# A change to a kernel

A Trainium2 kernel in Tile. Each change is traced through the code before it is run; then its result is given, and at the end why.

## The inputs

From the reference program:

~~~python
D_MODEL = 2048
BATCH = 1
SEQ = 256
DEPTH = 1
GRID_W = 64
GM_GROUPS = 8
GM_HEAD = 128
GM_WIDTH = GM_GROUPS * GM_HEAD
CHUNK = 128
NA_HEADS = 16
NA_HEAD_DIM = 64
NA_WIDTH = NA_HEADS * NA_HEAD_DIM
NA_KR = 8
NA_KC = 16
N_BRANCH = 2
IN_COLS = 2 * GM_WIDTH + 3 * NA_WIDTH + N_BRANCH * D_MODEL
D_FF = 5504
CONV_W = 3
RMS_EPS = 1e-6
LN_EPS = 1e-5
NEG_INF = -1e30
kernel_name = "hybrid_gmlp_natten_convffn_encoder"
_drawn_inputs = setup_inputs
def setup_inputs(seed: int = 0) -> dict:
    key = jax.random.key(seed)
    ks = jax.random.split(key, 17)
    f32 = jnp.float32
    n = lambda k, s: jax.random.normal(k, s, f32)
    return {
        "x": n(ks[0], (BATCH, SEQ, D_MODEL)),
        "norm_mix": 1.0 + 0.1 * n(ks[1], (DEPTH, D_MODEL)),
        "w_in": n(ks[2], (DEPTH, D_MODEL, IN_COLS)) * D_MODEL ** -0.5,
        "gm_ln_g": 1.0 + 0.1 * n(ks[3], (DEPTH, GM_WIDTH)),
        "gm_ln_b": 0.01 * n(ks[4], (DEPTH, GM_WIDTH)),
        "gm_w_s": n(ks[5], (DEPTH, GM_GROUPS, CHUNK, CHUNK)) * CHUNK ** -0.5,
        "gm_b_s": 1.0 + 0.1 * n(ks[6], (DEPTH, GM_GROUPS, CHUNK)),
        "na_rpb": 0.5 * n(ks[7], (DEPTH, NA_HEADS, 2 * NA_KR - 1, 2 * NA_KC - 1)),
        "w_branch": n(ks[8], (DEPTH, GM_WIDTH + NA_WIDTH, D_MODEL)) * GM_WIDTH ** -0.5,
        "w_out": n(ks[9], (DEPTH, D_MODEL, D_MODEL)) * D_MODEL ** -0.5,
        "norm_ffn": 1.0 + 0.1 * n(ks[10], (DEPTH, D_MODEL)),
        "w_up": n(ks[11], (DEPTH, D_MODEL, 2 * D_FF)) * D_MODEL ** -0.5,
        "conv_k": n(ks[12], (DEPTH, CONV_W, 2 * D_FF)) * CONV_W ** -0.5,
        "conv_b": 0.01 * n(ks[13], (DEPTH, 2 * D_FF)),
        "w_down": n(ks[14], (DEPTH, D_FF, D_MODEL)) * D_FF ** -0.5,
        "norm_final": 1.0 + 0.1 * n(ks[15], (D_MODEL,)),
    }
def setup_inputs(seed=0):
    import zlib
    import numpy as np
    out = dict(_drawn_inputs(seed))
    spreads = {}
    factors = {'gm_ln_b': 8.0, 'conv_b': 8.0}
    for name, (base, spread) in spreads.items():
        noise = np.random.default_rng([zlib.crc32(name.encode()), seed]).standard_normal(out[name].shape)
        drawn = base * np.exp(spread * noise) if base else spread * noise
        out[name] = __import__('jax').numpy.asarray(drawn.astype(out[name].dtype))
    for name, factor in factors.items():
        out[name] = (out[name] * factor).astype(out[name].dtype)
    return out
~~~

## The kernel

This version passes the check below. Parts that the changes do not touch are left out, as marked.

~~~python
from contextlib import ExitStack
import concourse.bass as bass
import concourse.tile as tile
from concourse import mybir
from concourse._compat import with_exitstack
from concourse.masks import make_identity
F32 = mybir.dt.float32
BF16 = mybir.dt.bfloat16
F32R = mybir.dt.float32r
AF = mybir.ActivationFunctionType
OP = mybir.AluOpType
AX = mybir.AxisListType
PSUM = bass.MemoryType.PSUM
T = 256
D = 2048
NT = T // 128
KD = D // 128
GMW = 1024
GMG = 8
HEADS = 16
NAW = 1024
DFF = 5504
NF = DFF // 128
IN_COLS = 2 * GMW + 3 * NAW + 2 * D
U0, V0, Q0, K0, VA0, GA0, GB0 = 0, 1024, 2048, 3072, 4096, 5120, 7168
RPB_R, RPB_C = 15, 31
NEG = -1e30
ROWS = T // 64
NBLK = 4
WIN = 32
WIN0 = (0, 8, 24, 32)
HPG = 4
RUN = (ROWS - 1) * RPB_C + WIN
RMS_EPS = 1e-6
LN_EPS = 1e-5
LOAD_AHEAD = 5
SPLIT_AHEAD = 3
WAKE = 9
V_QUADS, V_ORDER = ((5,), (0, 1, 6, 7, 8, 9, 10, 11, 12, 13, 2, 3, 4, 5, 14, 15))
VA_QUADS, VA_ORDER = ((2, 4, 6), (6, 7, 0, 1, 2, 3, 10, 11, 4, 5, 14, 15, 12, 13, 8, 9))
X_TURN = ((0, 0), (3, 1), (4, 2), (5, 3), (1, 4), (2, 5), (6, 6), (7, 9))
SPLIT_TO = (2, 4, 4, 7, 8, 8, 11, 12, 12)
STATS_AT, NORM_AT, LN_AT, LATE_AT, ATTN_AT = ((7, 8, 10, 11, 13, 14, 15, 16), 17, 31, 33, 2)
LOAD_ROWS, LOAD_WS, LOAD_LN, LOAD_LATE = ((8, 11, 14, 17), 30, (24, 26, 28), 20)
GELU_AT = (21, 18)
X_SUMS = ((1, 5, 6), (2, 12, 13), (6, 18, 19))
GATE_KEPT, GATE_MADE = (1, 2, 6), (0, 3, 4)
GATE_QUADS = ((0, 1, 2, 4, 5, 6),) * 2
GATE_ORDER = ((2, 3, 0, 1, 4, 5, 10, 11, 12, 13, 6, 7, 8, 9, 14, 15), (8, 9, 6, 7, 12, 13, 14, 15, 2, 3, 0, 1, 4, 5, 10, 11))
GATE_SPLIT = ({0: (2, 4, 3), 3: (1, 2, 1)}, {3: (2, 2, 2), 0: (4, 2, 1)})
GATE_TILES = (0, 1, 2, 0, 1, 2, 2, 1, 0)
GATE_FIRST = (40, (44, 46, 48, 48), (49, 51))
GATE_JOB = (3, (6, 6, 7, 7), (9, 12))
# ... lines 54 to 67 stand in the diff
DOWN_QUADS = (DOWN_PAIRS, (2, 4, 5, 6, 8, 9, 10, 12, 13, 14, 16, 17, 18))
DOWN_SPLIT = (6, 10, 14, 18)
DOWN_JOBS = ((1, 3), (5, 7), (9, 11), (13, 17))
FIN_AT = 36
@with_exitstack
def trunk_kernel(ctx, tc, x, x_t, vecs, w_in, ln_g, ln_b, w_st, b_s, rpb, w_branch, w_out, w_up, w_down,
                 norm_final, out):
    nc = tc.nc
    ctx.enter_context(tc.manual_schedule())
    def pool(name, side="left", bufs=1, space=None):
        kw = {} if space is None else {"space": space}
        st = ExitStack()
        p = st.enter_context(tc.tile_pool(name=name, bufs=bufs, side=side, reuse_waits="tile", **kw))
        return p, st
    def keep(name, side="left", bufs=1, space=None):
        p, st = pool(name, side, bufs, space)
        ctx.push(st)
        return p
    psum = keep("psum", bufs=8, space=PSUM)
    const = keep("const")
    wpool = keep("weights")
    tmp = keep("tmp")
    hpool = keep("hT")
    turns, turns_st = pool("turns")
    turns = {"p": turns}
    ypool, y_st = pool("yT", "right")
    junk = tmp.tile([128, 512], F32, name="junk")
    def bank():
        return psum.tile([128, 512], F32, name="bank")
    pieces = []
    def plan(src, row0, nk, blocks):
        first = len(pieces)
        for k in range(0, nk, 2):
            pieces.append((src, row0 + k * 128, min(2, nk - k), blocks, 128 * src.shape[-1]))
        return first
    def plan_wide(src, row0, order, c0):
        first = len(pieces)
        for k in order:
            pieces.append((src, row0 + k * 128, 2, (c0, 512, 1, 0), 512))
        return first
    raw, split_t = {}, {}
    whole, units, halved = {}, {}, set()
    n_loaded = [0]
    n_split = [0]
    def load_to(n):
        while n_loaded[0] < min(n, len(pieces)):
            i = n_loaded[0]
            n_loaded[0] += 1
            if i in preload:
                for f in preload[i]:
                    f()
            src, r0, kn, (c0, cn, nb, cs), step = pieces[i]
            if i in halved:
                kn = 1
            w = wpool.tile([128, 2, 512], F32, name="wraw", bufs=LOAD_AHEAD)
            ld = src.shape[-1]
            if i == 0:
                for k in range(kn):
                    nc.sync.dma_start(w[:, k, :cn], src[r0:r0 + 128, c0 + k * step:c0 + k * step + cn])
            elif nb == 1:
                nc.sync.dma_start(
                    w[:, :kn, :cn],
                    bass.AP(tensor=src.tensor, offset=src.offset + r0 * ld + c0,
                            ap=[[ld, 128], [step, kn], [1, cn]]))
            else:
                for b in range(nb):
                    nc.sync.dma_start(
                        w[:, :kn, b * cn:(b + 1) * cn],
                        bass.AP(tensor=src.tensor, offset=src.offset + r0 * ld + c0 + b * cs,
                                ap=[[ld, 128], [step, kn], [1, cn]]))
            raw[i] = w
            if i in whole:
                whole[i] = w
    def split_to(n):
        while n_split[0] < min(n, len(pieces)):
            i = n_split[0]
            n_split[0] += 1
            src, r0, kn, (c0, cn, nb, cs), step = pieces[i]
            w = raw.pop(i)
            h = wpool.tile([128, 2, 512], F32R, name="whi", bufs=SPLIT_AHEAD + 1)
# ... lines 148 to 187 left out
    def spread_products(g, ps, i, h, l):
        kind, n0, nk, m, acts, done = g
        k0 = 2 * (i - n0)
        def high(k):
            for b, p in enumerate(ps):
                nc.tensor.matmul(p, h[:, k - k0, b * 128:(b + 1) * 128], acts(k), start=k == 0, stop=k == nk - 1)
        def low(k):
            for b, p in enumerate(ps):
# ... lines 196 to 221 left out
    def run_group(g, by_block=0):
# ... lines 223 to 226 left out
        for i in range(n0, n1 - by_block):
# ... lines 228 to 231 left out
            if kind == "ws":
                spread_products(g, ps, i, h, l)
                continue
# ... lines 235 to 245 left out
    def wide(src, row0, order, c0, acts, quads, room, done, sums=None, stored=None, split=None, late=False, lead=4, behind=()):
        n0 = plan_wide(src, row0, order, c0)
        boxes = {}
        for q in quads:
# ... lines 250 to 259 left out
            if ready:
# ... lines 261 to 263 left out
                continue
# ... lines 265 to 271 left out
    def sum_acts_at(i, j, box, pair, room, name, early=False):
        at(i, lambda: act_sums(pair(), box, room, early))
# ... lines 274 to 295 left out
    def turned_sums(q, box):
        f, w = mg["f", q], out_sums_room("f", F32)
# ... lines 298 to 331 left out
    def run_wide(g, tail=0):
# ... lines 333 to 348 left out
        for i in range(n0, n1 - tail):
# ... lines 350 to 357 left out
            if q not in quads:
# ... lines 359 to 361 left out
                continue
            st, sp = q == quads[0], q == quads[-1]
            k, k1 = order[2 * q:2 * q + 2]
            if r == 0:
# ... lines 366 to 373 left out
                continue
# ... lines 375 to 597 left out
    at_pool = {}
    def ev_va_sums(P, i):
        def go():
            va = at_pool["va"] = [first_room(n, F32) for n in ("t13", "t24")]
            at_pool["va4"] = [[v[:, c] for c in range(2)] for v in va]
            post_sums(P, at_pool["va4"], junk)
        at(i + 1, go)
    def ev_va(ps, i):
        add_sums(ps, at_pool["va4"])
        va = at_pool["va"]
# ... lines 608 to 610 left out
        def windows(r):
            for b in range(NBLK):
                c0 = (r % 2) * 64 + WIN0[b]
                nc.gpsimd.dma_start(at_pool["v"][r * WIN:(r + 1) * WIN, b, :],
# ... lines 615 to 623 left out
    def ev_qk(j):
        def done(ps, i):
            a = turns["p"].tile([128, 4, T], F32, name="tk")
            for n, p in enumerate(ps):
                nc.scalar.activation(a[:, n], p[:, T:], AF.Copy)
                nc.vector.tensor_add(a[:, n], p[:, :T], a[:, n])
            def spread():
                rb = st1["rb"]
                q = at_pool["p"].tile([128, 2, T], F32, name="qp")
# ... lines 633 to 636 left out
                at_pool["qk", j] = (q, a)
# ... lines 638 to 640 left out
    def bias_start(i, g):
        A = at_pool["p"]
# ... lines 643 to 652 left out
        def keep_window(b):
            t, half = divmod(b, 2)
            own = slice(half * 64, (half + 1) * 64)
            bias = at_pool["bias", g][own, t]
# ... lines 657 to 673 left out
        def mask(t):
            if t == 0:
                at_pool["bias", g] = A.tile([128, NT, HPG, 128], F32, name="bias")
# ... lines 677 to 682 left out
    def attend(j, i):
        A = at_pool["p"]
        box = {}
        last = HEADS // 4 - 1
        def scores():
            q, a = at_pool.pop(("qk", j))
# ... lines 689 to 700 left out
            bias = at_pool["bias", j].rearrange("p t (s m) n -> p s t (m n)", s=2)
# ... lines 702 to 729 left out
        def apply():
            pT = box["pT"]
            pp = bank()
            for m in range(2):
                for b in range(NBLK):
                    for s in range(2):
                        h, q = 4 * j + 2 * m + s, (b % 2) * 64
                        nc.tensor.matmul(pp[s * 64:(s + 1) * 64, m * T + b * 64:m * T + (b + 1) * 64],
                                         at_pool["v"][:, b, h * 64:(h + 1) * 64],
                                         pT[:, 4 * s + 2 * (b // 2) + m, q:q + 64],
                                         start=True, stop=True, skip_group_check=True)
            at_pool["done"] = at_pool.get("done", 0) + 2
            for m in range(2):
                y, v = yT[GMG + 2 * j + m], packed(pp[:, m * T:(m + 1) * T])
                nc.scalar.activation(in_blocks(y[:, 0, :]), v, AF.Copy)
                nc.vector.tensor_sub(in_blocks(y[:, 1, :]), v, in_blocks(y[:, 0, :]).bitcast(F32))
        def point():
            if j > 1:
                at_pool["apply", j - 2]()
            if j:
                at_pool["turn", j - 1]()
            scores()
        def behind():
            at_pool["apply", j - 1]()
            turn()
        at_pool["turn", j], at_pool["apply", j] = turn, apply
        at(i, point)
        for n in range(2):
            at(i + 1 + n, lambda n=n: soft(range(4 * n, 4 * n + 4)))
            at(i + 4 + n, lambda n=n: weigh(range(4 * n, 4 * n + 4)))
        if j == last:
            at(i + 7, behind)
            at(i + 11, apply)
    mg = {}
    def gate_tile(br):
        mg["t", br] = mg["p"].tile([128, NT, 1024], F32, name=f"g{br}")
    def ev_gate(br, j):
        def done(ps, i):
            if j == 0:
                gate_tile(br)
            g = mg[br, j] = mg["t", br][:, :, j * 512:(j + 1) * 512]
            for t in range(NT):
                nc.scalar.activation(g[:, t, :], ps[t], AF.Sigmoid, scale=st1["r"][:, t:t + 1])
        return done
    def ev_gate_sums(br):
        def done(P, i):
            def go():
                gate_tile(br)
                mg["x", br] = [[mg["t", br][:, t, c * 512:(c + 1) * 512] for c in range(2)] for t in range(NT)]
                post_sums(P, mg["x", br], junk)
            at(i + 1, go)
        return done
    def ev_gate_wide(br):
        def done(ps, i):
            g = mg["t", br]
            add_sums(ps, mg["x", br])
            def sigmoid():
                for t in range(NT):
                    nc.scalar.activation(g[:, t, :], g[:, t, :], AF.Sigmoid, scale=st1["r"][:, t:t + 1])
            at(i + 1, sigmoid)
            for c in range(2):
                mg[br, 2 + c] = g[:, :, c * 512:(c + 1) * 512]
        return done
    def ev_branch(br, j):
        def done(ps, i):
            g = mg[br, j]
            for t in range(NT):
                nc.vector.tensor_mul(g[:, t, :], ps[t], g[:, t, :])
            if br == 1:
                both = [g[:, t, :] for t in range(NT)]
                if j == 1:
                    both = [room_f(2 + t) for t in range(NT)]
                mg["both", j] = both
                for t in range(NT):
                    nc.vector.tensor_add(both[t], g[:, t, :], mg[0, j][:, t, :])
                at(i + 1 if j == 3 else g_m2[0][1] + TURN_LATE if j == 1 else i + 2, lambda: turn_m(j))
        return done
    def open_m(half):
        p, mg["m_st", half] = pool(f"mT{half}")
        for c in range(half * 4, half * 4 + 4):
            mg["mT"] += new_pair(p, f"m{c}")
            mg["pairs"].append(pair_of[p, f"m{c}"])
# ... lines 812 to 818 stand in the diff
        ps = [bank() for _ in range(2)]
        for k2, p in enumerate(ps):
            for kk in range(2):
                c = k2 * 2 + kk
                for t in range(NT):
                    nc.tensor.transpose(p[:, kk * T + t * 128:kk * T + (t + 1) * 128],
                                        g[t][:, c * 128:(c + 1) * 128], ident)
        for k2, p in enumerate(ps):
            k = j * 4 + k2 * 2
            if k // 2 in OUT_PAIRS:
                nc.scalar.activation(room_f(k // 2), p, AF.Copy)
            split_pair(p, mg["mT"][k:k + 2], None)
    rs = {}
    def ev_sums(j, room):
        def done(P, i):
            x2 = rs["x2"]
            p1, p5, p6, p7 = P
            x11, x12, x21, x22 = (x2[:, t, c * 512:(c + 1) * 512] for t in range(2) for c in (j, j + 1))
            m = {}
            def first_half():
                ab, cd = room("t13", F32), room("t24", F32)
                m["v"], m["u3"], m["w"] = cd[:, 0], cd[:, 1], ab[:, 0]
                nc.scalar.activation(ab[:, 0], p1, AF.Copy)
                nc.vector.tensor_add(x11, p1, x11)
                nc.vector.tensor_sub(ab[:, 1], ab[:, 0], p6)
                nc.vector.tensor_add(m["v"], p5, ab[:, 1])
                nc.vector.tensor_add(m["u3"], p7, ab[:, 1])
                nc.vector.tensor_add(m["w"], p5, m["u3"])
            def second_half():
                nc.vector.tensor_sub(x12, x12, m["v"])
                nc.vector.tensor_add(x21, x21, m["u3"])
                nc.vector.tensor_sub(x22, x22, m["w"])
            at(i + 1, first_half)
            at(i + 2, second_half)
        return done
    def load_residual(j):
        nc.gpsimd.dma_start(rs["x2"][:, :, j * 512:(j + 1) * 512],
                            bass.AP(tensor=x.tensor, offset=x.offset + j * 512,
                                    ap=[[D, 128], [128 * D, NT], [1, 512]]))
    def ev_out(g):
        def done(ps, i):
            x2 = rs["x2"]
            for t in range(NT):
                for c in range(2):
                    v = x2[:, t, (2 * g + c) * 512:(2 * g + c + 1) * 512]
                    nc.vector.tensor_add(v, ps[t][c], v)
            def squares(j):
                for t in range(NT):
                    nc.scalar.activation(junk, x2[:, t, j * 512:(j + 1) * 512], AF.Square,
                                         accum_out=rs["ss"][:, t, j:j + 1])
            for c in range(2):
                at(i + TURN_X2[g] + c, lambda j=2 * g + c: turn_x2(j))
                at(i + 3 + c, lambda j=2 * g + c: squares(j))
            if g == 1:
                at(i + 5, norm2)
        return done
    def norm2():
        s = const.tile([128, NT], F32, name="ss2")
        nc.vector.tensor_reduce(s, rs["ss"], axis=AX.X, op=OP.add)
        r = rstd("n2", s, D, RMS_EPS)
        at(cur[0] + 3, lambda: rs.__setitem__("rb", bcast_cols(r)))
    def turn_x2(j):
        x2 = rs["x2"]
        for k2 in range(2):
            p = bank()
            for kk in range(2):
                c = j * 4 + k2 * 2 + kk
                for t in range(NT):
                    nc.tensor.transpose(p[:, kk * T + t * 128:kk * T + (t + 1) * 128],
                                        x2[:, t, c * 128:(c + 1) * 128], ident)
            k = j * 4 + k2 * 2
            rs["h", k], rs["h", k + 1] = new_pair(hpool, f"h{k // 2}")
            split_pair(p, (rs["h", k], rs["h", k + 1]), gffn[:, k:k + 2])
    ff = {}
    def ev_up(f0, nb):
        def done(ps, i):
            n = nb
            a = []
            own = {}
            for p in ps:
# ... lines 899 to 943 left out
        nc.scalar.activation(junk, columns_of(t, j) if v is None else v, AF.Square, accum_out=fin["ss"][:, t, j:j + 1])
# ... lines 945 to 1021 left out
    w_br, w_o, w_u, w_d = w_branch[0], w_out[0], w_up[0], w_down[0]
# ... lines 1023 to 1037 left out
    for n, (q, i, j) in enumerate(X_SUMS):
        sum_acts_at(i, j, first_sums[2 * q], lambda q=q: q,
                    lambda name, dt, i=i: first_room("s2" if name == "f" and i < 16 else name, dt), f"s{n}", True)
    g_u = [stationary(w_in2, 0, KD, U0 + j * 512, 512, 1, 0, xt, ev_u(j)) for j in range(2)]
    def g_qk(j):
        return stationary(w_in2, 0, KD, Q0 + j * 256, 256, 2, K0 - Q0, xt, ev_qk(j))
    def g_gate(br, j):
        return natural(w_in2, 0, KD, (GA0, GB0)[br] + j * 512, 512, xt, ev_gate(br, j))
    def g_branch(br, j):
        return natural(w_br, br * 1024, 8, j * 512, 512, lambda k: yT[br * 8 + k], ev_branch(br, j))
    g_at = [g_qk(0), g_gate(0, 0), g_qk(1), g_gate(1, 0), g_qk(2), g_gate(0, 1), g_qk(3), g_gate(1, 1),
            g_branch(0, 0), g_branch(0, 1)]
    g_m = [g_branch(1, 0), g_branch(1, 1)]
    m_sums = {2 * q: {} for q in OUT_PAIRS}
    g_kept, x_kept = {}, {}
    gate_turn, gate_held = [0], {}
    def split_read(kept, g, tile_of, queue=nc.gpsimd):
        def read(pair, box, n):
            u = box.setdefault("u", [])
            u.append([tile_of(pair, p + n) for p in "hl"])
            for t, src in zip(u[-1], kept[pair, g][n]):
                queue.dma_start(t.bitcast(F32), src)
            if len(u) == 2:
                split_sums(box, u)
        return read
    def kept_sums(pair, box):
        held = [s for p, s in gate_held.values() if p == pair]
        if held:
            box["s"] = held[0]
            return
        n = GATE_TILES[gate_turn[0]]
        gate_turn[0] += 1
        o = sums_room(f"s{n}", F32R)
        nc.sync.dma_start(o.bitcast(F32), x_kept[pair])
        box["s"] = sums_of(o)
        gate_held[n] = pair, box["s"]
    g_gw = [wide(w_in2, 0, GATE_ORDER[br], (GA0, GB0)[br] + 1024, xt, GATE_QUADS[br], sums_room,
                 (ev_gate_sums(br), ev_gate_wide(br)), stored=kept_sums, lead=(2, 4)[br], behind=((), (0,))[br],
                 split=(GATE_SPLIT[br], split_read(g_kept, br, lambda pair, name: sums_room("k" + name, F32R), nc.sync)))
            for br in range(2)]
    g_m2 = [g_branch(br, j) for j in (2, 3) for br in range(2)]
    out_room = {n: f"h{m}" for m, n in enumerate(("s0", "s1", "s2", "s3", "h13", "l13", "h24", "l24"))}
    def out_sums_room(name, dt):
        if name in ("s0", "s1", "s2", "s3"):
            return hpool.tile([128, 2, 512], dt, name=out_room[name])
        return sums_room("l24" if name == "f" else name, dt)
    def split_ahead(src, kept, room, high, queue, pair, g, c0, load_at, adds, splits, later, raw=None, last=False):
        box = {}
        def load():
            w = box["w"] = (at_pool[raw] if raw else room()).tile([128, 4, 512], F32, name="tw")
            ld = src.shape[-1]
            queue.dma_start(w, bass.AP(tensor=src.tensor, offset=src.offset + pair * 256 * ld + c0,
                                           ap=[[ld, 128], [128 * ld, 2], [1, 1024]]))
        def add(d, a, b):
            w = box["w"]
            nc.vector.tensor_add(w[:, d], w[:, a], w[:, b])
        def split(c):
            w = box["w"][:, c:c + 2]
            h = box[c] = room().tile([128, 2, 512], F32R, name=high(c))
            nc.scalar.activation(h, w, AF.Copy)
            nc.vector.tensor_sub(w.bitcast(F32R), w, h.bitcast(F32))
        def write(c, n):
            for dst, v in zip(kept[pair, g][n], (box[c].bitcast(F32), box["w"][:, c:c + 2])):
                queue.dma_start(dst, v)
        at(load_at, load)
        for i, (d, a, b) in zip(adds, ((0, 0, 1), (1, 1, 3), (3, 0, 3), (2, 2, 3))):
            if last:
                at(i - 1, lambda i=i, d=d, a=a, b=b: at(i, lambda: add(d, a, b)))
            else:
                at(i, lambda d=d, a=a, b=b: add(d, a, b))
        for i, c, name in zip(splits, (0, 2), ("13", "24")):
            at(i, lambda c=c: split(c))
            at(i + later, lambda c=c, name=name: write(c, name))
    def split_rows(name, pair, g):
        return {m: [dram.tile([128, 2, 512], F32, name=f"{name}_{h}{m}_{pair}_{g}") for h in "hl"]
                for m in ("13", "24")}
    def out_split_tile(pair, name):
        if pair == OUT_SET:
            return hpool.tile([128, 2, 512], F32R, name=out_room[name])
        return rs["twice"].tile([128, 2, 512], F32R, name=name)
    t_kept = {}
# ... lines 1119 to 1126 stand in the diff
    for n, (pair, br) in enumerate((pair, br) for br in range(2) for pair in GATE_SPLIT[br]):
        g_kept[pair, br] = split_rows("gate", pair, br)
        i, (a, b, c) = (g_at[2 * n][1], GATE_JOB) if n else (0, GATE_FIRST)
        split_ahead(w_in2, g_kept, lambda: at_pool["jobs"],
                    lambda c: f"th{c}", nc.sync, pair, br, (GA0, GB0)[br] + 1024, i + a, [i + k for k in b],
                    [i + k for k in c], 3, "jobs2" if n else "jobs")
    def keep_sums(q):
        nc.gpsimd.dma_start(x_kept[q], first_sums[2 * q]["tile"].bitcast(F32))
    for n, q in enumerate(GATE_KEPT):
        at(KEEP_AT[n], lambda q=q: keep_sums(q))
    for q in GATE_KEPT + GATE_MADE:
        x_kept[q] = dram.tile([128, 2, 512], F32, name=f"xsums{q}")
    def sums_job(q, i, j, tiles):
        box = {}
        def sums():
            w, box["o"] = tiles()
            box["w"], a = w, x_pairs[q]
            f = w[:, 0].rearrange("p (k t) -> p k t", k=2)
            nc.vector.tensor_add(f, a[:, :, 0, :].bitcast(F32), a[:, :, 1, :].bitcast(F32))
            act_blocks(w[:, 1], *(f[:, k, t * 128:(t + 1) * 128] for k in range(2) for t in range(2)))
        def split():
            w, o = box["w"], box["o"]
            nc.scalar.activation(o[:, 0], w[:, 1], AF.Copy)
            nc.vector.tensor_sub(o[:, 1], w[:, 1], o[:, 0].bitcast(F32))
        at(i, sums)
        at(j, split)
        at(j + 2, lambda: nc.gpsimd.dma_start(x_kept[q], box["o"].bitcast(F32)))
    def in_y(names):
        return [ypool.tile([128, 2, 512], dt, name=n) for n, dt in zip(names, (F32, F32R))]
    def in_jobs():
        t = at_pool["jobs2"].tile([128, 4, 512], F32, name="tw")
        return t[:, :2], t[:, 2:].bitcast(F32R)
    for q, i, j, w, o in GATE_SUMS:
        sums_job(q, i, j, lambda w=w, o=o: in_y((w, o)))
    sums_job(GATE_MADE[-1], g_at[8][1] + GATE_LATE, g_at[8][1] + GATE_LATE + 1, in_jobs)
    for n, q in enumerate(OUT_PAIRS):
        i = g_m2[0][1] + OUT_SUMS[n]
        at(i, lambda n=n, q=q: turned_sums(q, m_sums[2 * q]))
        at(i + 1, lambda n=n, q=q: act_sums_split(m_sums[2 * q], out_sums_room, f"s{n}"))
    g_up = []
    for f in range(0, NF, 2):
        nb = min(2, NF - f)
        g_up.append(stationary(w_u, 0, KD, f * 128, nb * 128, 2, DFF, lambda k: rs["h", k], ev_up(f, nb)))
    h_room = {n: f"h{i}" for i, n in enumerate(("t13", "t24", "h13", "h24", "l13", "l24", "s0", "s1"))}
    def down_room(name, dt):
        return hpool.tile([128, 2, 512], dt, name=h_room[name])
    def stored(pair, box):
        n = ff["turn"] = (ff.get("turn", -1) + 1) % 3
        o = ff["twice"].tile([128, 2, 512], F32R, name="s2") if n == 2 else down_room(f"s{n}", F32R)
        nc.gpsimd.dma_start(o.bitcast(F32), ff["kept"][pair])
        box["s"] = sums_of(o)
    def down_split_tile(pair, name):
        return ff["twice"].tile([128, 2, 512], F32R, name=name)
    d_kept = {}
    def down_order(g):
        free = [p for p in range(NF // 2) if p not in DOWN_PAIRS]
        kept = list(DOWN_PAIRS)
        pairs = [(kept if q in DOWN_QUADS[g] else free).pop(0) for q in range(NF // 2)]
        return tuple(2 * p + kk for p in pairs for kk in range(2)) + (NF - 1,)
    g_dn = [wide(w_d, 0, down_order(g), g * 1024, lambda k: ff["a"][k], DOWN_QUADS[g], down_room,
                 (ev_sums(2 * g, down_room), ev_down if g == 0 else finish), stored=stored,
                 split=({p: (6, 6) for p in DOWN_SPLIT}, split_read(d_kept, g, down_split_tile))) for g in range(2)]
    ff["kept"] = {p: dram.tile([128, 2, 512], F32, name=f"sums{p}") for p in DOWN_PAIRS}
    for p, turn in zip(DOWN_SPLIT, DOWN_JOBS):
        for g in range(2):
            d_kept[p, g] = split_rows("down", p, g)
            i = g_up[turn[g]][1]
            split_ahead(w_d, d_kept, lambda: ff["more"], lambda c: "so", nc.gpsimd, p, g, g * 1024, i, range(i + 6, i + 10), (i + 10, i + 12), 0)
    first_chunk = X_TURN[1][0]
    preload[2] = [lambda: load_xt(2 * first_chunk, 1)]
    preload[3] = [lambda: load_xt(2 * first_chunk + 1, 1)]
    for n, (c, _) in enumerate(X_TURN[2:]):
        preload.setdefault(n + 4, []).append(lambda c=c: load_xt(2 * c, 2))
    for n, i in enumerate(LOAD_ROWS):
        preload.setdefault(i, []).append(lambda n=n: load_x(512 * n, 512))
    at(0, lambda: x_split(0))
    at(0, lambda: split_to(1))
    at(1, lambda: x_split(2 * first_chunk))
    at(1, lambda: split_to(3))
    at(1, lambda: x_split(2 * first_chunk + 1))
    for c, i in X_TURN[2:]:
        at(i, lambda c=c: x_chunk(c))
    def x_stats(c, t):
        nc.scalar.activation(junk, xs[:, t, c * 512:(c + 1) * 512], AF.Square, accum_out=xsq[:, t, c:c + 1])
    for n, i in enumerate(STATS_AT):
        at(i, lambda n=n: x_stats(*divmod(n, 2)))
# ... lines 1213 to 1221 left out
    for n, (dst, src) in enumerate(((gm_pool["g"], ln_g), (gm_pool["b"], ln_b),
# ... lines 1223 to 1226 left out
    def open_attn():
        xin_st.close()
        A, at_pool["st"] = pool("attn")
        at_pool["p"] = A
        at_pool["v"] = A.tile([128, NBLK, NAW], F32, name="vw")
        bias_start(g_u[1][1] + 2, 0)
        at_pool["jobs"], at_pool["jobs_st"] = pool("jobs")
# ... lines 1234 to 1238 left out
    run_group(g_at[0])
    G_st.close()
    at_pool["jobs2"], jobs2_st = pool("jobs2")
    mg["p"], mg_st = pool("merge", "right")
    mg["fp"], f_st = pool("turned", "right")
    for g in g_at[1:]:
        run_group(g)
    run_group(g_m[0])
    assert at_pool["done"] == HEADS // 2
    jobs2_st.close()
    at_pool["jobs_st"].close()
    at_pool["st"].close()
# ... lines 1251 to 1278 left out
    for half in (1, 0):
        mg["m_st", half].close()
# ... lines 1281 to 1320 left out
def kernel(**inputs):
# ... lines 1322 to 1339 left out
    for i, (shape, dtype) in enumerate(_OUTS):
# ... lines 1341 to 1347 left out
~~~

## The check

Each version is built for the chip and then run in the instruction-level simulator with its race detector on. The run must end, and the outputs must be finite and agree with the reference within bounds. A version can fail by a data race, a semaphore race, a deadlock, NaN or inf, wrong values, a read of memory that it has not written, or a refusal by the build. The simulator fills memory that was never written with NaN and refuses most reads of bytes that still belong to an earlier tile. Tile gives a tile its slot at its first write; tiles of one tag take their slots in the order in which the code first writes them, while other ready work may be reordered; a deadlock over slots is found when the kernel is built.

## Change 1, to the kernel above

~~~diff
--- before.py
+++ after.py
@@ -54,14 +54,15 @@
 GATE_SUMS = ((0, 38, 40, "y4", "y5"), (3, 39, 40, "y6", "y7"))
 GATE_LATE, Y_LATE, TURN_LATE = 7, 44, 2
 KEEP_AT = (22, 25, 29)
-OUT_PAIRS = (0, 1, 2, 3, 4)
-OUT_SUMS = (1, 3, 6, 9, 13)
-OUT_QUADS = ((1, 2, 3, 4, 5),) * 2
-OUT_ORDER = ((10, 11, 0, 1, 6, 7, 2, 3, 8, 9, 4, 5, 12, 13, 14, 15),) * 2
+OUT_PAIRS = (0, 1, 2, 3, 4, 5)
+OUT_SUMS = (1, 3, 6, 9, 13, 14)
+OUT_QUADS = ((1, 2, 3, 4, 5), (1, 2, 3, 4, 5, 6))
+OUT_ORDER = ((10, 11, 0, 1, 6, 7, 2, 3, 8, 9, 4, 5, 12, 13, 14, 15), (12, 13, 10, 11, 0, 1, 6, 7, 2, 3, 8, 9, 4, 5, 14, 15))
 OUT_SET = 3
 OUT_JOB = (10, (15, 15, 15, 15), (17, 20))
-OUT_SPLIT = ({3: (16, 14), 4: (5, 5)}, {3: (12, 10), 4: (12, 10)})
-TURN_X2 = (13, 1)
+OUT_SPLIT = ({3: (16, 14), 4: (5, 5)}, {5: (8, 7), 3: (10, 9), 4: (6, 5)})
+OUT_THIRD = (5, 1), 8, (10, 10, 11, 11), (12, 13)
+TURN_X2 = (15, 1)
 Y_GAP = 224
 PAD = 16
 DOWN_PAIRS = (3, 5, 6, 7, 9, 10, 11, 13, 14, 15, 17, 18, 19)
@@ -812,7 +813,7 @@
     mg["mT"], mg["pairs"] = [], []
     def room_f(q):
         if ("f", q) not in mg:
-            mg["f", q] = mg["fp"].tile([128, 512], F32, name=f"f{q}")
+            mg["f", q] = mg["fp"].tile([128, 512], F32, name=f"f{q % 5}")
         return mg["f", q]
     def turn_m(j):
         g = mg["both", j]
@@ -1119,8 +1120,15 @@
     g_o = [wide(w_o, 0, OUT_ORDER[g], g * 1024, lambda k: mg["mT"][k], OUT_QUADS[g], sums_room,
                 (ev_sums(2 * g, sums_room), ev_out(g)), m_sums, split=(OUT_SPLIT[g], split_read(t_kept, g, out_split_tile)), late=g == 0) for g in range(2)]
     dram = keep("dram", space=bass.MemoryType.DRAM)
-    for n, (pair, g) in enumerate((pair, g) for g in range(2) for pair in OUT_SPLIT[g]):
+    third, load_third, add_third, split_third = OUT_THIRD
+    out_jobs = [(pair, g) for g in range(2) for pair in OUT_SPLIT[g] if (pair, g) != third]
+    for n, (pair, g) in enumerate([*out_jobs, third]):
         t_kept[pair, g] = split_rows("out", pair, g)
+        if (pair, g) == third:
+            i = g_at[0][1]
+            split_ahead(w_o, t_kept, lambda: at_pool["jobs"], lambda c: f"th{c}", nc.gpsimd, pair, g, g * 1024, i + load_third,
+                        [i + a for a in add_third], [i + a for a in split_third], 0, raw="jobs2")
+            continue
         i = g_at[2 * n][1]
         split_ahead(w_o, t_kept, lambda: at_pool["jobs"], lambda c: f"th{c}", nc.sync, pair, g, g * 1024, i + OUT_JOB[0], [i + a for a in OUT_JOB[1]],
                     [i + a for a in OUT_JOB[2]], 4, last=True)
~~~

### Trace

1. Hunks in order.
 - Constants: `OUT_PAIRS` gains 5, and `OUT_SUMS` gains 14. Half 1 gets six quads, a new order, and a split read for pair 5. `OUT_THIRD` is new, and `TURN_X2[0]` goes from 13 to 15.
 - `room_f`: the tag becomes `f{q % 5}`, so q=5 uses the slot of `f0` in pool `turned` (one buffer, [128,512] F32).
 - Job loop: `(5, 1)` is taken out of the ordinary jobs and gets its own `split_ahead`, with raw tile `tw` in `jobs2`, `th0`/`th2` in `jobs`, new DRAM tiles, and the gpsimd queue.

2. Order tables. Half 0 is unchanged: its pairs by q are 5,0,3,1,4,2,6,7, and quads 1..5 are pairs 0,3,1,4,2. Half 1 is (12,13),(10,11),(0,1),(6,7),(2,3),(8,9),(4,5),(14,15), or pairs 6,5,0,3,1,4,2,7. All 16 k appear once. Quads 1..6 are pairs 5,0,3,1,4,2, exactly the set of `OUT_PAIRS`, so each has a box in `m_sums`. Half 0 has pair 5 at q=0, outside its quads, and takes it plainly. No k is dropped or doubled.

3. Is f0 free when pair 5 is turned? Let b = `g_m2[0][1]`. A branch group has 8 k, so 4 pieces. `g_m2` starts are b, b+4, b+8, b+12. `turned_sums(0)` stands at b+1. `turn_m(2)` is placed at `i + 2` after the group at b+4, at b+10, and writes `room_f(4)` and `room_f(5)` (k=8 and k=10). The second f0 tile is therefore first written nine pieces after the visible reader of the first. `mg["f", 0]` and `mg["f", 5]` are separate entries, so no handle is confused. The `both` rooms of j=1 are f2 and f3. `turned_sums(5)` at b+14 follows the write at b+10. The tag change closes on `if ("f", q) not in mg`.

4. The scratch of `turned_sums` is `out_sums_room("f", F32)`, that is tag `l24` of `sums_room`. Pair 4 fills it at b+13 and its `act_sums_split` is at b+14. Pair 5's `turned_sums` is at b+14 as well. The loop registers, for n=4, `at(13)` then `at(14, act_sums_split)`, and only then, for n=5, `at(14, turned_sums)`. If callbacks of one index run in registration order, the old tile is read before the new is written. At b+15 pair 5 is split. Pair 4 used to end at b+14.

5. Could the first weight sums of `g_o[0]` take `l24` before b+15? Half 0 begins at b+16 if nothing is planned between, and its first quad is at b+18. `lead=4` could mean b+14, but `late=g == 0` adjusts something in that group. The lines of `wide` that decide this are left out. A new `l24` tile written ahead of pair 5's last read would be a slot cycle. This stays open.

6. `act_sums_split(..., f"s{n}")` gives n=5 the name `s5`. `out_sums_room` sends only s0..s3 to `hpool`, so s4 already goes to `sums_room`, and s5 now follows it. The body of `sums_room` is left out. It must accept the name and have 4096 more bytes per partition. Neither can be formed from the printed lines. The space total cannot be summed.

7. Third job. Let s = `g_at[0][1]`, where `g_at[0]` has 8 pieces. The load is at s+8, the first index of `g_at[1]`. `jobs2` is opened right after `run_group(g_at[0])`, so `at_pool["jobs2"]` exists. Adds come at s+10,10,11,11, splits at s+12 and s+13, and writes follow at once since `later` is 0. The `at(split)` is registered before `at(write)`, so the tile in `box[c]` exists. Add order is column 0, 1, 3, 2, and all four precede the first split, as the in-place use of `w` needs.

8. Do its tiles collide with other jobs?
 - `jobs2` `tw`: the next user is gate job n=1 at `g_at[2][1] + 3` = s+19, after s+13.
 - `jobs` `th0`/`th2`: gate job 0 splits at 49 and 51 and writes at 52 and 54. From the printed planning s looks like 48 (two wides of 16 and two groups of 8), so the third job's splits are at 60 and 61.
 - Ordinary out job 0 splits at s+17 = 65 and s+20 = 68.
 The first writes of each tag are thus 49, 60, 65 and 51, 61, 68, and each earlier tile has had its DMA issued before. Tile orders the reuse by the reading DMA's completion. The Trainium skill's DMA page says that a queue alone does not order dependent transfers; here the tracked tile gives the wait.

9. DRAM source. `split_rows("out", 5, 1)` fills `t_kept[5, 1]` before its `split_ahead`. Both halves, "13" and "24", are written at s+12 and s+13, long before `split_read` loads them. The other four jobs keep n=0..3 and `g_at[0,2,4,6]`, so no schedule moved. Operands are ACT copy, DVE subtract and DMA on SBUF and DRAM, all legal for those engines.

10. Landing tiles. Let c be half 1's start. Reading each pair's two numbers as leads, pair 4 of half 0 is used at c-8 and c-7 (q=4). Pair 5 of half 1 (q=1, c+2) with lead 8 is read from about c-6. It shares `rs["twice"]` tags with pair 4. Pair 4 of half 1 (q=5, c+10) with lead 6 is read from about c+4, after pair 5's quad at c+2, c+3. Pair 3 (q=3, c+6) with lead 10 is at c-4, after half 0's pair 3 at c-12. The uses alternate without overlap under that reading.

11. `TURN_X2`. Half 0 ends at c-1 and hands `ev_out` i = c, so `turn_x2(0)` and `(1)` move from c+13, c+14 to c+15, c+16. They overwrite h0..h3, which hold s0..s3. The last quad, pair 2 (s2, h2), is at c+12, c+13, so the shift of two matches the extra quad. The four P banks are emptied by `first_half` one piece after the last quad, the same distance from `turn_x2` as before. `turn_x2(2)` is at c+17, after `ev_out`. It writes h4, h5, whose pair 3 tiles ended at c+7.

12. Arithmetic. Pair 5 in half 1 goes through the same seven products, with activations and weights summed on both sides, so the values stay finite and close.

13. Weighing. No printed line yields a fault. The riskiest new access is f0's second tenant, closed by b+1 against b+10. What remains is hidden: room and name for `s5` (a build refusal), and the `l24` turn at b+15 (a deadlock). The matched shifts in `TURN_X2`, the split leads and the tag modulo fit together, so the forecast is that the version passes.

Verdict before the run: it passes the check (chance of passing: 69 in 100).

### Result

The version passed the check.

## Why change 1 passed

A near version deadlocked:

~~~text
DeadlockException: Deadlock detected!
Tile bank_5941 (needed by I-5942, InstMatmult from kernel.py::888) is waiting for a slot of tag 'bank' (without tag= or offset=, a tile's tag is its name) of pool 'psum' (bufs=8); all of that tag's slots are held by bank_5661, bank_5662, bank_5663, bank_5664, bank_5715, bank_5716, bank_5717, bank_5718.
Tile wraw_6151 (needed by I-6152, InstDMACopy from kernel.py::135) is waiting for a slot of tag 'wraw' (without tag= or offset=, a tile's tag is its name) of pool 'weights' (bufs=5); all of that tag's slots are held by wraw_5934, wraw_5973, wraw_6020, wraw_6081, wraw_6100.
[cut]
~~~

From that version to this one:

~~~diff
--- before.py
+++ after.py
@@ -63,5 +63,5 @@
 OUT_SPLIT = ({3: (16, 14), 4: (5, 5)}, {5: (8, 7), 3: (10, 9), 4: (6, 5)})
 OUT_THIRD = (5, 1), 8, (10, 10, 11, 11), (12, 13)
-TURN_X2 = (13, 1)
+TURN_X2 = (15, 1)
 Y_GAP = 224
 PAD = 16
~~~

`turn_x2(0)` could most easily have broken. It is queued by `at(i + TURN_X2[g] + c, ...)` while half 1 of the output product accumulates, and it takes fresh banks from a pool with `bufs=8`.

With c as half 1's start, i is c. Half 1 now has quads 1 to 6, so its last quad runs at c+12 and c+13 instead of ending at c+11. Its four sum banks `p1, p5, p6, p7` are read by `first_half` at c+14.

`TURN_X2 = (15, 1)` puts the first transposes at c+15, after the last quad's matmuls. With 13 they stood at c+13, ahead of the c+13 matmuls in TensorE's stream. They needed a bank, while the sum banks could be released only after matmuls queued behind them.

The near version's message shows this. `bank_5941`, needed by `I-5942`, an `InstMatmult` that is likely a transpose of `turn_x2`, waits while two sets of four banks hold all eight slots. Likely one set is the sums and the other the plain products. The waiting `wraw_6151` likely follows from the stalled consumers.

The two versions differ only in that constant. The deciding rule comes from the code and the message: under `tc.manual_schedule()`, a queued instruction cannot wait for a slot whose release depends on later instructions of its own engine.

On a chip. No chip run of this version is shown, and a pass in the simulator leaves that open.

The trace in hindsight. The forecast was right. Step 11 decided it: the last quad at c+12 and c+13, the sum banks emptied one piece later, and the turns moved to c+15 and c+16. It did not spell out that at c+12 the pool's eight banks are all held.

One step is false. Step 13 says "The riskiest new access is f0's second tenant". That one has nine pieces of room, b+1 against b+10. The tight place is the bank at c+15, with no piece to spare, and the near version deadlocked over it at c+13.

Steps 5 and 6 rested on left-out lines, and step 10 on a guessed reading of the leads. The pass settles that `s5` finds room and that the `l24` turn causes no deadlock.

To carry over. When a group that holds PSUM banks gains an accumulation step under a fixed schedule, recount for every transpose queued during it whether a bank is freed by instructions ahead of it, the last matmuls on TensorE and the bank's readers on their engines alike, and move its offset by the added pieces.
